# A change to a kernel

A Trainium2 kernel in Tile. Each change is traced through the code before it is run; then its result is given, and at the end why.

## The inputs

From the reference program:

~~~python
D_MODEL = 1024
BATCH = 1
SEQ = 4096
DEPTH = 1
DEC_BATCH = 1
DEC_SEQ = 32
PAST_LEN = 4096
CHUNK = 64
WINDOW = 128
D_MIX = D_MODEL
ATTN_WIDTH = D_MIX // 2
GLA_WIDTH = D_MIX - ATTN_WIDTH
HEAD_DIM = 64
N_HEADS = ATTN_WIDTH // HEAD_DIM
N_KV_HEADS = 2
GQA_GROUP = N_HEADS // N_KV_HEADS
ROT_DIM = HEAD_DIM // 4
ROPE_THETA = 500000.0
GLA_HEADS = 4
GLA_DV = GLA_WIDTH // GLA_HEADS
GLA_DK = GLA_DV // 2
GLA_RANK = 16
GATE_TAU = 16.0
NORM_EPS = 1e-6
IN_SIZES = (N_HEADS * HEAD_DIM, N_KV_HEADS * HEAD_DIM, N_KV_HEADS * HEAD_DIM, ATTN_WIDTH,
            GLA_HEADS * GLA_DK, GLA_HEADS * GLA_DK, GLA_WIDTH, GLA_WIDTH, GLA_RANK)
D_IN = sum(IN_SIZES)
kernel_name = 'hymba_swa_sink_gla_streaming_step'
_drawn_inputs = setup_inputs
def setup_inputs(seed: int = 0) -> dict:
    key = jax.random.key(seed)
    ks = jax.random.split(key, 13)
    nrm = jax.random.normal
    f32 = jnp.float32
    return {
        'x_prompt': nrm(ks[0], (BATCH, SEQ, D_MODEL), f32),
        'x_sample': nrm(ks[1], (DEC_BATCH, DEC_SEQ, D_MODEL), f32),
        'cache_k': nrm(ks[2], (DEPTH, DEC_BATCH, WINDOW, N_KV_HEADS, HEAD_DIM), f32),
        'cache_v': nrm(ks[3], (DEPTH, DEC_BATCH, WINDOW, N_KV_HEADS, HEAD_DIM), f32),
        'state_gla': 0.5 * nrm(ks[4], (DEPTH, DEC_BATCH, GLA_HEADS, GLA_DK, GLA_DV), f32),
        'norm_pre_w': 1.0 + 0.01 * nrm(ks[5], (DEPTH, D_MODEL), f32),
        'w_in': nrm(ks[6], (DEPTH, D_MODEL, D_IN), f32) * (D_MODEL ** -0.5),
        'attn_sinks': 0.5 * nrm(ks[7], (DEPTH, N_HEADS), f32),
        'w_gk_up': nrm(ks[8], (DEPTH, GLA_RANK, GLA_HEADS * GLA_DK), f32) * (GLA_RANK ** -0.5),
        'b_gk': 0.1 * nrm(ks[9], (DEPTH, GLA_HEADS * GLA_DK), f32),
        'gla_norm_w': 1.0 + 0.01 * nrm(ks[10], (DEPTH, GLA_DV), f32),
        'w_out': nrm(ks[11], (DEPTH, D_MIX, D_MODEL), f32) * (D_MIX ** -0.5),
        'norm_post_w': 1.0 + 0.01 * nrm(ks[12], (DEPTH, D_MODEL), f32),
    }
def setup_inputs(seed=0):
    import zlib
    import numpy as np
    out = dict(_drawn_inputs(seed))
    spreads = {}
    factors = {'norm_pre_w': 3.659,
     'attn_sinks': 64.0,
     'gla_norm_w': 38.265,
     'norm_post_w': 46.317,
     'cache_k': 8.0,
     'cache_v': 8.0,
     'state_gla': 3.75}
    for name, (base, spread) in spreads.items():
        noise = np.random.default_rng([zlib.crc32(name.encode()), seed]).standard_normal(out[name].shape)
        drawn = base * np.exp(spread * noise) if base else spread * noise
        out[name] = __import__('jax').numpy.asarray(drawn.astype(out[name].dtype))
    for name, factor in factors.items():
        out[name] = (out[name] * factor).astype(out[name].dtype)
    return out
~~~

## The kernel

This version passes the check below. Parts that the changes do not touch are left out, as marked.

~~~python
from contextlib import ExitStack
import concourse.bass as bass
import concourse.tile as tile
from concourse import mybir
from concourse.masks import make_identity
from concourse._compat import with_exitstack
F32 = mybir.dt.float32
BF16 = mybir.dt.bfloat16
U8 = mybir.dt.uint8
F32R = mybir.dt.float32r
I32 = mybir.dt.int32
AF = mybir.ActivationFunctionType
# ... lines 13 to 15 left out
DRAM = bass.MemoryType.DRAM
P = 128
D = 1024
KC = D // P
SEQ = 4096
NS = 32
TB = 256
# ... lines 23 to 53 left out
):
    nc = tc.nc
    T = SEQ + NS
    NBLK = SEQ // TB
    LAST = NBLK - 1
    SB = NBLK // 2
    XB = TB + NS
    GC = 260
    wp = ctx.enter_context(tc.tile_pool(name="wp", bufs=1))
    cp = ctx.enter_context(tc.tile_pool(name="cp", bufs=1))
    xp = ctx.enter_context(tc.tile_pool(name="xp", bufs=16))
    sp = ctx.enter_context(tc.tile_pool(name="sp", bufs=3))
    ep = ctx.enter_context(tc.tile_pool(name="ep", bufs=1))
    dp = ctx.enter_context(tc.tile_pool(name="dp", bufs=1, space=DRAM))
    pm = ctx.enter_context(tc.tile_pool(name="pm", bufs=4, space=PSUM))
    pc = ctx.enter_context(tc.tile_pool(name="pc", bufs=4, space=PSUM))
    mixg_d = dp.tile([512, T], F32, name="mixg_d")
    mixa_d = dp.tile([512, T], F32, name="mixa_d")
# ... lines 72 to 78 stand in the diff
    xss_d = dp.tile([8, P, 2 * NS], F32, name="xss_d")
    COMBOS = ("V11", "V12", "S1", "S2", "S3", "V22", "S4")
    w_ = lambda name, *ks: [f"w{8 * COMBOS.index(name) + k}" for k in ks]
    k_ = lambda *ks: [f"k{k}" for k in ks]
    RINGS = {
        "raw1": k_(*range(6)), "T1": k_(6, 7, 8, 9), "out1": k_(*range(10, 17)), "gts": k_(17), "wu": k_(18),
        "raw": k_(0, 1, 2, 3), "vg": k_(6, 7, 8, 9, 11, 16) + w_("S3", 1, 3), "dec": k_(12, 13, 14, 15),
        "qk": k_(4, 5) + w_("S3", 4, 5), "ea": k_(10) + w_("S3", 0), "og": w_("S3", 6, 7),
        "rst": w_("S3", 2), "ats": w_("S4", 0, 1), "F": w_("S4", *range(2, 8)), "smp": w_("V22", *range(8)), "pre": w_("V22", 0, 1, 2, 3), "pre2": w_("V22", 4, 5, 6, 7),
        "rs": k_(0, 1, 2, 3), "rows": k_(12, 13), "kb": k_(14, 15, 18), "vT": k_(4, 5), "q": k_(*range(6, 12)),
        "st3": k_(16, 17) + w_("S4", 7), "pp": w_("S3", *range(5)), "pT": w_("S3", 5, 6, 7) + w_("S4", 0, 1, 2),
        "v": w_("S4", 3, 4, 5), "vc": w_("S4", 6), "smp3": w_("V11", *range(7)),
        "raw4": k_(10, 11, 18, 12, 0), "T4": k_(13, 1, 2), "c4": k_(3, 4, 7, 9, 14), "xo4": k_(16, 17, 5, 15, 8), "junk": k_(6),
    }
    turn = {}
    def sl(ring, shape, name, dt=F32):
        i = turn[ring] = turn.get(ring, -1) + 1
        slot = RINGS[ring][i % len(RINGS[ring])]
        return wp.tile(shape, dt, name=name, tag=slot)
    def xt(shape, name, dt=F32R):
        return xp.tile(shape, dt, name=name, tag="x")
    def el_tile(i, shape, name, dt=F32):
        return ep.tile(shape, dt, name=name, tag=f"e{i}")
    def w_tile(slot, shape, name):
        return wp.tile(shape, F32R, name=name, tag=f"w{slot}")
    def mm_bank(name):
        return pm.tile([P, 512], F32, name=name, tag="mm")
    def ch_bank(name):
        return pc.tile([P, 512], F32, name=name, tag="ch")
    nc.scalar.preload_act_table_set("natural_log_exp_and_others")
    npre_sb = cp.tile([P, KC], F32, name="npre_sb")
    def rsqrt_mean(out, ssum, n, width, tag):
        rows, n_ = ssum.shape
        w_ = sp.tile([P, 4, width], F32, name=f"w_{tag}", tag=f"rw{width}", bufs=2)
        v, l, r0, q = [w_[:rows, j, :n_] for j in range(4)]
        nc.vector.tensor_scalar(v, ssum, 1.0 / n, EPS, op0=ALU.mult, op1=ALU.add)
        nc.scalar.activation(l, v, AF.Ln)
        nc.scalar.activation(r0, l, AF.Exp, scale=-0.5)
        nc.vector.tensor_tensor(q, r0, r0, op=ALU.mult)
        nc.vector.tensor_tensor(q, q, v, op=ALU.mult)
        nc.vector.tensor_scalar(q, q, -0.5, 1.5, op0=ALU.mult, op1=ALU.add)
        nc.vector.tensor_tensor(out, r0, q, op=ALU.mult)
# ... lines 121 to 123 left out
    def split_w(hi, lo, st, scale):
        nc.scalar.activation(hi, st, AF.Copy, scale=scale)
        nc.vector.scalar_tensor_tensor(lo, st, scale, hi.bitcast(F32), op0=ALU.mult, op1=ALU.subtract)
    W = {}
    def w_combo(name, k, n):
        base = 8 * COMBOS.index(name) + 2 * k
        W.setdefault(name, [None] * 4)[k] = hl = [w_tile(base + s, [P, n], f"{name}_{k}{'hl'[s]}") for s in range(2)]
        return hl
    def product(outs, name, x_, first):
        xh, xl = x_
        n = outs[0].shape[1]
        for j, o_ in enumerate(outs):
            for k in range(4):
                wh, wl = [t_[:, j * n : j * n + n] for t_ in W[name][k]]
# ... lines 138 to 169 stand in the diff
        sub = lambda a, b, nm: (lambda t_: (nc.vector.tensor_tensor(t_, a, b, op=ALU.subtract), t_)[1])(sl(ring, [P, 4, P], nm))
        t_ = {"A11": A11, "A12": A12, "A22": A22}
        t_["T1"] = sub(A21, A11, "T1")
        t_["T2"] = sub(A22, t_["T1"], "T2")
        t_["T3"] = sub(A22, A21, "T3")
        t_["T4"] = sub(A12, t_["T2"], "T4")
        for nm in order:
            hl = out[nm] = [xt([P, 4, P], nm + s) for s in "hl"]
            split(*hl, t_[nm], nc.gpsimd)
        return out
    ORDER = ("A11", "A12", "T2", "T3", "T1", "A22", "T4")
    def quarter(ring, src, t0):
        st = sl(ring, [P, 4, P], "xq")
        nc.sync.dma_start(st, src[:, t0 : t0 + P].rearrange("(c p) t -> p c t", p=P))
        return st
    def stacks(srcs, ring, slot):
        stk = el_tile(slot, [P, KC, P], "stk", F32R)
# ... lines 187 to 189 left out
        st = sl(ring, [P, KC, NS], "xs")
        for h in range(2):
            nc.sync.dma_start(st[:, 4 * h : 4 * h + 4], srcs[h][:, SEQ:T].rearrange("(c p) t -> p c t", p=P))
        split(stk[:, :, 0:NS], stk[:, :, NS : 2 * NS], st)
        d_ = sp.tile([P, 4, NS], F32, name="xd", tag="half", bufs=1)
# ... lines 195 to 197 left out
    def sample_rows(stk, std, ng, n):
        outs = {}
        for c_ in range(2):
            for j in range(ng):
                o_ = outs[c_, j] = mm_bank("pss")[:, :n]
                for k in range(KC):
                    x_ = std[:, k - 4] if c_ and k >= 4 else stk[:, k]
# ... lines 205 to 212 left out
    def w_rest(k, n, raw, sc, dst, eng):
        v11, v22, n2, v12 = raw
        nc.vector.scalar_tensor_tensor(n2, v11, sc(1, k), n2, op0=ALU.mult, op1=ALU.subtract)
        h, l = dst("S2", k)
        nc.scalar.activation(h, n2, AF.Copy, scale=-1.0)
        nc.vector.scalar_tensor_tensor(l, n2, -1.0, h.bitcast(F32), op0=ALU.mult, op1=ALU.subtract)
        yield
        nc.vector.tensor_tensor(v22, v22, n2, op=ALU.add)
        split(*dst("S3", k), v22, eng)
        yield
        nc.vector.scalar_tensor_tensor(v12, v12, sc(2, k), n2, op0=ALU.mult, op1=ALU.add)
        split(*dst("S4", k), v12, eng)
    def proj_T(ps, w_of, hs, ls, n):
        for k in range(KC):
            wh, wl = w_of(k)
            for i, (a, b) in enumerate(((wh, hs[k]), (wh, ls[k]), (wl, hs[k]))):
                nc.tensor.matmul(ps, a, b[:, :n], start=(k == 0 and i == 0), stop=(k == KC - 1 and i == 2))
            if k % 4 == 3:
                yield 12 * n / 2.4
    def proj_T2(ps, w_of, hs, ls):
        for k in range(KC):
            for j in range(2):
                wh, wl = w_of(k, j)
                for i, (a, b) in enumerate(((wh, hs[k]), (wh, ls[k]), (wl, hs[k]))):
                    nc.tensor.matmul(ps[:, j], a, b[:, :TB], start=(k == 0 and j == 0 and i == 0), stop=(k == KC - 1 and j == 1 and i == 2))
            if k % 2 == 1:
                yield 12 * TB / 2.4
    def row_scale(t0, n, dst):
        nc.sync.dma_start(dst[:, :n], rs_d[t0 : t0 + n].rearrange("t o -> o t").to_broadcast([P, n]))
    def silu_gate(x_, e):
        nc.scalar.activation(e, x_, AF.Exp, scale=-1.0)
        nc.scalar.activation(e, e, AF.Ln, bias=1.0)
# ... lines 245 to 268 stand in the diff
        def ld(i, j, k, slot_):
            kk = k + 4 * (j - 1)
            st = (ep if slot_[0] == "e" else wp).tile([P, 2, GC], F32, name="wst", tag=slot_)
            nc.sync.dma_start(st[:, :, :256], w_in[kk * P : kk * P + P, NA + 512 * i : NA + 512 * i + 512].rearrange("p (j n) -> p j n", j=2))
            nc.gpsimd.tensor_copy(st[:, :, 256:], lrs[:, kk, 8 * i - 8 : 8 * i].rearrange("p (j n) -> p j n", j=2))
            return st.rearrange("p j n -> p (j n)")
        sc = lambda j, k: npre_sb[:, k + 4 * j - 4 : k + 4 * j - 3]
        slot = lambda name, k, s_: f"w{8 * COMBOS.index(name) + 2 * k + s_}"
        raws = {}
        dst = lambda name, k: w_combo(name, k, 2 * GC)
        def std(k):
            sc1, sc2 = sc(1, k), sc(2, k)
            v11 = ld(1, 1, k, slot("S3", k, 0))
            v22 = ld(2, 2, k, slot("S4", k, 1))
            s1 = ld(2, 1, k, slot("S4", k, 0))
            split_w(*dst("V11", k), v11, sc1)
            nc.scalar.activation(v22, v22, AF.Copy, scale=sc2)
            nc.vector.scalar_tensor_tensor(s1, s1, sc1, v22, op0=ALU.mult, op1=ALU.add)
            split(*dst("S1", k), s1)
            split(*dst("V22", k), v22)
            raws[k] = (v11, v22, s1)
        def v12(k):
            raws[k] += (ld(1, 2, k, ("e0", "e1", "k17", "k18")[k]),)
            split_w(*dst("V12", k), raws[k][3], sc(2, k))
        V1["rest"] = lambda k: [None for _ in w_rest(k, 2 * GC, raws[k], sc, dst, None)]
        c = {}
        put = lambda nm, src, eng=None: c.update({nm: (lambda hl: (split(*hl, src, eng or nc.gpsimd), hl)[1])([xt([P, 4, P], nm + s) for s in "hl"])})
        h0, h1 = xT[0:512], xT[512:1024]
        A11 = quarter("raw1", h0, 0)
        nc.sync.dma_start(npre_sb, npre)
        nc.sync.dma_start(lrs, w_in[:, c0 + 1024 : c0 + 1040].rearrange("(c p) n -> p c n", p=P))
        put("A11", A11, nc.vector)
# ... lines 301 to 305 left out
        A12 = quarter("raw1", h1, 0)
        A22 = quarter("raw1", h1, P)
        put("A12", A12)
        D1, D2 = [sl("T1", [P, 4, P], f"D{i}") for i in (1, 2)]
        nc.vector.tensor_tensor(D1, A12, A11, op=ALU.subtract)
        nc.vector.tensor_tensor(D2, A22, A21, op=ALU.subtract)
        put("A22", A22)
# ... lines 313 to 316 left out
        V1["s"] = stacks((h0, h1), "raw1", 2)
        c["blk"] = 0
        return c
    def load1(blk):
        t0 = blk * TB
        q = [[None, None], [None, None]]
        for kh in range(2):
            for t in range(2):
                q[t][kh] = quarter("raw1", xT[512 * kh : 512 * kh + 512], t0 + t * P)
        if blk == 1:
            c = {}
            for t in range(2):
                d_ = sl("T1", [P, 4, P], f"D{t}")
                nc.vector.tensor_tensor(d_, q[t][1], q[t][0], op=ALU.subtract)
                for nm, s_ in ((f"A{t + 1}1", q[t][0]), (f"A{t + 1}2", q[t][1]), (f"D{t + 1}", d_)):
                    c[nm] = [xt([P, 4, P], nm + s) for s in "hl"]
                    split(*c[nm], s_, nc.gpsimd)
        else:
            c = combos(q, "T1", ORDER)
        c["blk"] = blk
        return c
    def out1(c, nm, t):
# ... lines 339 to 347 stand in the diff
            nc.scalar.copy(out1(c, "11", 0)[:, j], c["Y"][j])
        elif what == "P2":
            o_ = c["c11"]
            nc.vector.tensor_tensor(o_[:, j], c["X"][j], o_[:, j], op=ALU.add)
            if j:
                store1(o_, P, t0, False)
        elif what == "P6":
            nc.scalar.copy(out1(c, "21", 0)[:, j], c["Y"][j])
        elif what == "P5":
            o_ = out1(c, "22", 1)
            nc.scalar.copy(o_[:, j], c["Y"][j])
            nc.vector.tensor_tensor(o_[:, j], c["Z"][j], o_[:, j], op=ALU.add)
            if j:
                store1(o_, P, t0 + P, True)
        elif what == "P3":
            o_ = out1(c, "12", 1)
# ... lines 364 to 370 stand in the diff
                store1(o_, P, t0, True)
    def plain1(c, order):
        outs = {}
        for t, c_, j, k in order:
            if (t, c_, j) not in outs:
                outs[t, c_, j] = (mm_bank if (len(outs) // 4) % 2 == 0 else ch_bank)("ps0")[:, :GC]
            a = c[f"A{t + 1}1" if k < 4 else f"D{t + 1}" if c_ else f"A{t + 1}2"]
            w = W[(("V11", "V12"), ("S1", "V22"))[c_][k // 4]][k % 4]
            for i, (s_, hl) in enumerate(((0, 0), (0, 1), (1, 0))):
                nc.tensor.matmul(outs[t, c_, j], a[s_][:, k % 4], w[hl][:, j * GC : j * GC + GC], start=(k == 0 and i == 0), stop=(k == KC - 1 and i == 2))
            yield 3 * GC / 2.4
# ... lines 382 to 385 left out
                else:
                    nc.scalar.copy(o_[:, j], outs[t, c_, j])
                if j:
                    store1(o_, P, c["blk"] * TB + t * P, c_ == 1)
    def proj1(blk, c):
        if blk < 2:
            tcj = [(t, c_, j) for t in range(2) for c_ in range(2) for j in range(2)]
            yield from plain1(c, [q_ + (k,) for k in range(KC) for q_ in tcj] if blk == 0 else [q_ + (k,) for q_ in tcj for k in range(KC)])
# ... lines 394 to 412 stand in the diff
            z = sl("out1", [P, 2, GC], "zs")
            for j in range(2):
# ... lines 415 to 421 stand in the diff
        make_identity(nc, ident)
        gnw_sb = cp.tile([P, 1], F32, name="gnw_sb")
        nc.sync.dma_start(gnw_sb, gnw)
        bgk_sb = cp.tile([P, 2], F32, name="bgk_sb")
        nc.sync.dma_start(bgk_sb, bgk)
        msk = cp.tile([P, P], U8, name="msk")
        mski = sl("raw1", [P, P], "mski", I32)
        nc.sync.dma_start(mski, causal)
        nc.gpsimd.tensor_copy(msk, mski)
        ones_c = cp.tile([P, 1], F32, name="ones_c")
        nc.vector.memset(ones_c, 1.0)
        sk = cp.tile([P, 4], F32, name="sk")
        for e_ in range(2):
            nc.sync.dma_start(sk[64 * e_ : 64 * e_ + 64], sinks[:, e_ * 4 : e_ * 4 + 4].to_broadcast([64, 4]))
        nsk = cp.tile([P, 4], F32, name="nsk")
        nc.vector.tensor_scalar(nsk, sk, -1.0, None, op0=ALU.mult)
        G.update(ident=ident, gnw=gnw_sb, bgk=bgk_sb, msk=msk, ones=ones_c, sk=sk, nsk=nsk)
    def gla_consts():
        rst2 = sl("rst", [P, 2, 256], "rst")
        rst = rst2[:, 0].bitcast(BF16)
        nc.gpsimd.memset(rst, 1.0)
        nc.gpsimd.memset(rst.rearrange("p (s t) -> p s t", t=64)[:, :, 0:1], 0.0)
        wus = sl("raw", [16, 256], "wus")
        nc.sync.dma_start(wus, wup)
        wu = sl("wu", [80, 256], "wu", F32R)
        nc.gpsimd.memset(wu.bitcast(F32), 0.0)
        nc.scalar.activation(wu[0:16], wus, AF.Copy)
        nc.vector.tensor_tensor(wu[32:48], wus, wu[0:16].bitcast(F32), op=ALU.subtract)
        nc.scalar.activation(wu[64:80], wus, AF.Copy)
        gts = sl("gts", [80, 2, TB], "gts", F32R)
        nc.gpsimd.memset(gts.bitcast(F32), 0.0)
        G.update(rst=rst, wu=wu, R2=rst2[:, 1], gts=[gts[:, i] for i in range(2)], nb=0, nt=0)
    def gla_state():
        ats = G["ats"] = [sl("ats", [P, 2, 2, P], f"ats{i}") for i in range(2)]
        for t_ in ats:
# ... lines 457 to 459 left out
    def t_weights(key, slots, cols):
        w = W[key] = [None] * KC
        def part(k):
            st = sl("raw", [P, 512], "wst")
            nc.sync.dma_start(st, w_in[k * P : (k + 1) * P, cols : cols + 512])
            w[k] = [w_tile(s_, [P, 512], f"{key}{k}{'hl'[i]}") for i, s_ in enumerate(slots(k))]
# ... lines 466 to 471 left out
    def load2(blk):
        nt = XB if blk == SB else TB
        t0 = blk * TB
        hs, ls = [], []
        for h in range(4):
            src = xT[256 * h : 256 * h + 256].rearrange("(c p) t -> p c t", p=P)
            hl = [xt([P, 2, XB], "gx" + s) for s in "hl"]
            for a_, n, t1 in ((0, TB, t0), (TB, NS, SEQ))[: 2 if nt == XB else 1]:
# ... lines 480 to 482 left out
            for s_, t_ in enumerate(hl):
                t_ = t_.bitcast(F32)
                nc.sync.dma_start(xs_d[blk * 8 + 2 * h + s_].rearrange("p (c t) -> p c t", c=2), t_[:, :, :TB])
                if nt == XB:
                    nc.sync.dma_start(xss_d[2 * h + s_].rearrange("p (c t) -> p c t", c=2), t_[:, :, TB:])
            hs += [hl[0][:, c] for c in range(2)]
            ls += [hl[1][:, c] for c in range(2)]
        cs = []
# ... lines 491 to 504 stand in the diff
                    nc.gpsimd.memset(tv, 0.0)
                for t_, d_ in ((tv, vl_d), (tg, gl_d)):
                    nc.sync.dma_start(t_[:pt].rearrange("p j n -> p (j n)"), d_[t0 + i * P : t0 + i * P + pt])
                c["v"].append(tv)
                c["g"].append(tg[:pt])
            cs.append(c)
        return dict(hs=hs, ls=ls, cs=cs)
    def decay(c, wait=12500):
        key, n = c["key"], c["n"]
        ntl, pt = max(1, n // P), min(n, P)
        smp = key == "s"
        gt = G["gts"][G["nb"] % 2]
        G["nb"] += 1
        yield wait
# ... lines 519 to 528 stand in the diff
        yield 4000
        pu = ch_bank("psu").rearrange("p (c t) -> p c t", t=TB)
        ta, tb = [sp.tile([P, 2, NS], F32, name=nm + "s", tag=nm + "s", bufs=1) if smp else sl("dec", [P, 2, TB], nm) for nm in ("ta", "tb")]
        for j in range(2):
            nc.tensor.matmul(pu[:, j, :n], G["wu"][:, j * P : (j + 1) * P], gt[:, :n], start=True, stop=True)
        for j in range(2):
            nc.scalar.activation(ta[:, j], pu[:, j, :n], AF.Abs, bias=G["bgk"][:, j : j + 1])
            nc.vector.tensor_scalar(tb[:, j], pu[:, j, :n], G["bgk"][:, j : j + 1], 0.0, op0=ALU.add, op1=ALU.min)
# ... lines 537 to 539 left out
        cm = sp.tile([P, 2, 2], F32, name="cm", tag="cm", bufs=2)
        if n == TB:
            nc.vector.tensor_tensor_scan(ta.rearrange("p a t -> p (a t)"), G["rst"], tb.rearrange("p a t -> p (a t)"), 0.0, op0=ALU.mult, op1=ALU.add)
# ... lines 543 to 546 left out
        else:
            for j in range(2):
                nc.vector.tensor_tensor_scan(ta[:, j], G["rst"][:, 1 : 1 + n], tb[:, j], 0.0, op0=ALU.mult, op1=ALU.add)
            nc.vector.memset(cm, 0.0)
        fm = sp.tile([P, 2, 2], F32, name="fm", tag="fm", bufs=3)
# ... lines 552 to 554 left out
        el = sp.tile([P, 2, 2], F32, name="el", tag="el", bufs=3)
        for i in range(ntl):
            nc.vector.tensor_copy(el[:, :, i], tb[:, :, i * P + pt - 1])
        rb = c["R"].unsqueeze(1).to_broadcast([P, 2, n])
        nc.gpsimd.tensor_tensor(tb, tb, rb, op=ALU.mult)
# ... lines 560 to 571 left out
    def mix(c):
        key, t0, n, qf, kf, fm, el = [c[k] for k in ("key", "t0", "n", "q", "k", "fm", "el")]
        ident = G["ident"]
        smp = key == "s"
        ntl, pt = max(1, n // P), min(n, P)
# ... lines 577 to 603 left out
        def outputs(i, at, kn):
# ... lines 605 to 621 left out
            for p_ in range(2):
                for e_, r_ in enumerate(halves):
                    nc.tensor.matmul(po[e_][:pt, p_], qf[r_, p_, tw], Sm[r_, p_], start=False, stop=(p_ == 1), skip_group_check=True)
            og = sl("smp" if smp else "og", [P, 512], "og")[:pt]
            for e_ in range(2):
                nc.scalar.activation(og.rearrange("p (a b e) -> p b a e", a=2, b=2)[:, e_], po[e_][:pt], AF.Square)
            s4 = sp.tile([P, 4], F32, name="s4", tag="s4", bufs=2)[:pt]
            nc.vector.tensor_reduce(s4, og.rearrange("p (h e) -> p h e", h=4), axis=AX.X, op=ALU.add)
            rh = sp.tile([P, 4], F32, name="rh", tag="rh", bufs=2)[:pt]
            rsqrt_mean(rh, s4, P, 4, "h")
            nc.vector.tensor_scalar(rh, rh, c["rc"][:pt, i : i + 1], None, op0=ALU.mult)
            for h in range(4):
                nc.vector.scalar_tensor_tensor(og[:, h * P : (h + 1) * P], po[h % 2][:pt, h // 2], rh[:, h : h + 1],
                                               sg[:, h // 2, h % 2 * P : h % 2 * P + P], op0=ALU.mult, op1=ALU.mult)
            return og
        G["ne"] = G.get("ne", 0) + 1
        mx = sp.tile([P, 4, NS], F32, name="mxs", tag="half", bufs=1) if smp else el_tile(G["ne"] % 2, [P, 4, TB], "mxg")
        def mixT(i, og):
            px = ch_bank("px").rearrange("p (h t) -> p h t", t=P)
            for h in range(4):
                nc.tensor.transpose(px[:, h, :pt], og[:, h * P : (h + 1) * P], ident[:pt, :pt])
            nc.scalar.copy(mx[:, :, i * P : i * P + pt], px[:, :, :pt])
        yield 2500
        a0 = scores(0)
        yield 3000
        if ntl == 2:
            a1 = scores(1)
            yield 2600
        o0 = outputs(0, *a0)
# ... lines 651 to 659 stand in the diff
        if smp:
            nc.sync.dma_start(nss, G["s"])
        elif c["blk"] == LAST:
            nc.sync.dma_start(nsp, G["p"])
    def proj2(blk, ld):
        hs, ls, cs = ld["hs"], ld["ls"], ld["cs"]
        last = blk == SB
        if blk == 0:
            gla_state()
        if blk < LAST:
            for c in NXT["c"]["cs"]:
                launch("d" if c["key"] == "p" else "s", decay(c))
        def qk_tile(c, nm):
            if nm not in c:
                c[nm] = sp.tile([P, 2, NS], F32, name=nm + "s", tag=nm + "s", bufs=1) if c["key"] == "s" else sl("qk", [P, 2, TB], nm + "f")
            return c[nm]
        sgT = el_tile(2, [P, 4, TB], "sgT")
        sgs = sp.tile([P, 4, NS], F32, name="sgs", tag="sgs", bufs=1) if last else None
        def use_qk(nm, c2, src, c):
            m = src.shape[1]
            nc.vector.scalar_tensor_tensor(qk_tile(c, nm)[:, c2 : c2 + m], src, 0.125 if nm == "q" else 1.0,
                                           c["tb" if nm == "q" else "ta"][:, c2 : c2 + m], op0=ALU.mult, op1=ALU.mult)
        def use_g(j, src, c):
            m, n = src.shape[1], c["n"]
            xa = (sgs if c["key"] == "s" else sgT)[:, j : j + m, :n]
            nc.vector.tensor_tensor(xa, src, c["R"].unsqueeze(1).to_broadcast([P, m, n]), op=ALU.mult)
            e = sp.tile([P, 1, NS], F32, name="eas", tag="raws", bufs=2) if n < P else sl("ea", [P, 2, TB], "ea")[:, :m, :n]
            silu_gate(xa, e)
        groups = [("qk", 2 * j, lambda c2, src, c, nm=nm: use_qk(nm, c2, src, c)) for j, nm in enumerate("qk")]
        gates = [("ga", 2 * j, lambda c2, src, c, j=j: use_g(2 * j + c2, src, c)) for j in range(2)]
        for key, cc, use in gates + groups if blk == 0 else groups + gates:
            w = W[key]
            if last:
                for c2 in range(2):
                    ps = mm_bank("psb")
# ... lines 695 to 700 left out
            else:
                ps = mm_bank("psb").rearrange("p (c t) -> p c t", t=TB)
# ... lines 703 to 742 left out
    def proj3(blk, loaded):
        hs, ls = loaded
        last = blk == SB
        cs = [dict(key="p", t0=blk * TB, n=TB, off=0, blk=blk, q=[])]
# ... lines 747 to 799 left out
        def vtransp(c):
            n, smp = c["n"], c["key"] == "s"
            ntl, pt = max(1, n // P), min(n, P)
# ... lines 803 to 823 left out
        for pair in (kvs, *qs_):
            if last:
                for key, cc, use in pair:
                    w = W[key]
                    ps = mm_bank("psa")
# ... lines 829 to 831 left out
            else:
                w = W[pair[0][0]]
                ps = mm_bank("psa").rearrange("p (c t) -> p c t", t=TB)
# ... lines 835 to 849 left out
    def attn_chain(c):
        key, t0, n, blk, kb = c["key"], c["t0"], c["n"], c["blk"], c["kb"]
        ident, sk = G["ident"], G["sk"]
        smp = key == "s"
        ntl, nu, pt = max(1, n // P), min(2, (n + 63) // 64), min(n, P)
# ... lines 855 to 864 left out
        bank = lambda nm: (ch_bank if OUT["on"] else mm_bank)(nm)
# ... lines 866 to 870 left out
        def scores(i):
# ... lines 872 to 874 left out
            for u in range(nu):
                k0, nk, _, _ = parts(i, u)
# ... lines 877 to 896 left out
            for u in range(nu):
                _, nk, tile_, _ = parts(i, u)
# ... lines 899 to 905 left out
            for g in range(2):
                for b in range(2):
                    for u in range(nu):
                        _, nk, tile_, _ = parts(i, u)
# ... lines 910 to 916 left out
        def transp(i, pps):
# ... lines 918 to 921 left out
            for u in us + ["c"]:
                ps = bank("ppT").rearrange("p (g b t) -> p g b t", g=2, b=2)
# ... lines 924 to 984 left out
    OUT = dict(on=False)
    wo_d = dp.tile([len(COMBOS) * 8, P, 512], F32, name="wo_d")
    def weights4_make(k):
        done = []
        def ld(i, j):
            st = sl("pre", [P, 512], "wst")
            kk = k + 4 * (j - 1)
            nc.sync.dma_start(st, w_out[kk * P : kk * P + P, 512 * (i - 1) : 512 * i])
            return st
        def flush():
            for name, hl in done:
                for s_ in range(2):
                    nc.sync.dma_start(wo_d[8 * COMBOS.index(name) + 2 * k + s_], hl[s_].bitcast(F32))
            done.clear()
        def dst(name, k_):
            flush()
            hl = [sl("pre2", [P, 512], "wo", F32R) for _ in range(2)]
            done.append((name, hl))
            return hl
        v11, v22, s1 = ld(1, 1), ld(2, 2), ld(2, 1)
        split_w(*dst("V11", k), v11, 1.0)
        nc.scalar.activation(v22, v22, AF.Copy, scale=G["gnw"])
        yield
        nc.vector.tensor_tensor(s1, s1, v22, op=ALU.add)
        split(*dst("S1", k), s1)
        yield
        split(*dst("V22", k), v22)
        yield
        v12 = ld(1, 2)
        split_w(*dst("V12", k), v12, G["gnw"])
# ... lines 1015 to 1020 stand in the diff
                nc.sync.dma_start(t_.bitcast(F32), wo_d[8 * COMBOS.index(name) + 2 * k + s_])
        return [lambda k=k: part(k) for k in range(4)]
    def load_npw():
        npw = OUT["npw"] = el_tile(2, [P, D], "npw")
        nc.sync.dma_start(npw, npost.to_broadcast([P, D]))
    def load4(blk):
        t0 = blk * TB
        q = [[None, None], [None, None]]
        srcs = (mixa_d, mixg_d)
        for t, kh in ((0, 0), (0, 1), (1, 0), (1, 1)) if blk == 0 else ((0, 0), (1, 0), (1, 1), (0, 1)):
            q[t][kh] = quarter("raw4", srcs[kh], t0 + t * P)
        if blk == 0:
            c = {}
            for t in range(2):
                d_ = xt([P, 4, P], f"D{t}", F32)
                nc.vector.tensor_tensor(d_, q[t][1], q[t][0], op=ALU.subtract)
                for nm, s_ in ((f"A{t + 1}1", q[t][0]), (f"A{t + 1}2", q[t][1]), (f"D{t + 1}", d_)):
                    c[nm] = [xt([P, 4, P], nm + s) for s in "hl"]
                    split(*c[nm], s_, nc.gpsimd)
        else:
            c = combos(q, "T4", ORDER)
        c["blk"] = blk
        return c
    def post(cts, pt, r0):
        xo = [sl("xo4", [P, 512], "xo")[:pt] for _ in range(2)]
        for g in range(2):
            nc.sync.dma_start(xo[g], x[r0 : r0 + pt, 512 * g : 512 * g + 512])
        s2 = sp.tile([P, 2], F32, name="s2", tag="s2", bufs=2)[:pt]
        yw = []
        for g, (ct, sb) in enumerate(cts):
            junk = sl("junk", [P, 512], "junk", BF16)[:pt]
            nc.scalar.activation(junk, ct[:pt], AF.Square, accum_out=s2[:, g : g + 1])
            o_ = ct[:pt] if sb else sl("c4", [P, 512], "yw")[:pt]
            nc.vector.tensor_tensor(o_, ct[:pt], OUT["npw"][:pt, 512 * g : 512 * g + 512], op=ALU.mult)
            yw.append(o_)
        sm = sp.tile([P, 1], F32, name="sm", tag="sm", bufs=2)[:pt]
        nc.vector.tensor_tensor(sm, s2[:, 0:1], s2[:, 1:2], op=ALU.add)
        rp = sp.tile([P, 1], F32, name="rp", tag="rp", bufs=2)[:pt]
        rsqrt_mean(rp, sm, D, 1, "p")
        for g in range(2):
            nc.vector.scalar_tensor_tensor(xo[g], yw[g], rp, xo[g], op0=ALU.mult, op1=ALU.add)
            nc.sync.dma_start(y[r0 : r0 + pt, 512 * g : 512 * g + 512], xo[g])
    def ev4(c, what, j):
        t0 = c["blk"] * TB
        new = lambda nm: c.setdefault(nm, sl("c4", [P, 512], nm))
        if what == "P1":
            nc.scalar.copy(new("c11"), c["Y"][0])
        elif what == "P2":
            nc.vector.tensor_tensor(c["c11"], c["X"][0], c["c11"], op=ALU.add)
        elif what == "P6":
            nc.scalar.copy(new("c21"), c["Y"][0])
        elif what == "P5":
            o_ = new("c22")
            nc.scalar.copy(o_, c["Y"][0])
# ... lines 1075 to 1081 stand in the diff
        if blk == 0:
            outs = {}
            for c_ in range(2):
                for t in range(2):
                    o_ = outs[t, c_] = mm_bank("ps0")
                    for h in range(2):
                        name = (("V11", "V12"), ("S1", "V22"))[c_][h]
                        a = c[f"A{t + 1}1" if h == 0 else f"D{t + 1}" if c_ else f"A{t + 1}2"]
                        for t_, _ in product([o_], name, a, h == 0):
                            yield t_
                    if c_ and t == 0:
                        OUT["s"] = stacks((mixa_d, mixg_d), "T4", 0)
# ... lines 1094 to 1103 stand in the diff
        for c_ in range(2):
            z, tmp = [sl("c4", [P, 512], nm) for nm in ("zs", "zt")]
# ... lines 1106 to 1112 stand in the diff
            phases.append((ld, pj, b))
            if b == (1 if pj is proj1 else 0) and pj_s is not None:
                phases.append((None, pj_s, None))
    with tc.manual_schedule(engines={mybir.EngineType.PE}):
        now = 0.0
        lanes = {"p": [], "s": [], "d": []}
        due = dict.fromkeys(lanes, 0.0)
        NXT = {}
        def launch(l_, ch):
            if not lanes[l_]:
                due[l_] = now
            lanes[l_].append(ch)
        def stage_due():
            ready = [l_ for l_ in lanes if lanes[l_] and due[l_] <= now]
            return min(ready, key=lambda l_: due[l_]) if ready else None
        def run_stage(l_):
            want = next(lanes[l_][0], None)
            if want is None:
                lanes[l_].pop(0)
            else:
# ... lines 1133 to 1138 stand in the diff
            todo, after, per = [], 0, 1
            if (pj, b) == (proj1, 0):
                todo, after = [], 0
            if (pj, b) == (proj1, 1):
# ... lines 1143 to 1151 stand in the diff
                todo, after, per = w3, 8, 2
            if (pj, b) == (proj3, LAST - 1):
                todo = weights4("V11") + weights4("V12")
            if (pj, b) == (proj3, LAST):
                todo, after = [load_npw] + weights4("S2"), 4
            if (pj, b) == (proj4, 0):
                todo, per = weights4("S3") + weights4("S4"), 4
            if ld is not None:
                later = [p for p in phases[s_ + 1 :] if p[0] is not None]
                NXT["c"] = later[0][0](later[0][2]) if later else None
            steps = 0
            fl = pj(b, cur)
            while True:
                l_ = stage_due()
                if l_ is not None:
                    run_stage(l_)
                    continue
                want = next(fl, None)
                if want is None:
# ... lines 1171 to 1173 left out
                for _ in range(per if steps > after else 0):
                    if todo and not (OUT["on"] and lanes["p"]):
                        (todo.pop(0) or int)()
            while todo:
                (todo.pop(0) or int)()
            if (pj, b) == (proj3, LAST):
                for part in weights4("S1") + weights4("V22"):
# ... lines 1181 to 1186 left out
def _consts(np):
    T = SEQ + NS
# ... lines 1189 to 1256 left out
~~~

## The check

Each version is built for the chip and then run in the instruction-level simulator with its race detector on. The run must end, and the outputs must be finite and agree with the reference within bounds. A version can fail by a data race, a semaphore race, a deadlock, NaN or inf, wrong values, a read of memory that it has not written, or a refusal by the build. The simulator fills memory that was never written with NaN and refuses most reads of bytes that still belong to an earlier tile. Tile gives a tile its slot at its first write; tiles of one tag take their slots in the order in which the code first writes them, while other ready work may be reordered; a deadlock over slots is found when the kernel is built.

## Change 1, to the kernel above

~~~diff
--- before.py
+++ after.py
@@ -72,7 +72,6 @@
     rs_d = dp.tile([T, 1], F32, name="rs_d")
     vl_d = dp.tile([T, 2 * GC], F32, name="vl_d")
     gl_d = dp.tile([T, 2 * GC], F32, name="gl_d")
-    lr_d = dp.tile([T, 16], F32, name="lr_d")
     sg_d = dp.tile([NBLK, P, 4 * TB], F32, name="sg_d")
     sgs_d = dp.tile([P, 4 * NS], F32, name="sgs_d")
     xs_d = dp.tile([NBLK * 8, P, 2 * TB], F32, name="xs_d")
@@ -138,32 +137,24 @@
                 for i, (a, b) in enumerate(((xh, wh), (xh, wl), (xl, wh))):
                     nc.tensor.matmul(o_, a[:, k], b, start=(first and k == 0 and i == 0), stop=(k == 3 and i == 2), skip_group_check=True)
             yield 12 * n / 2.4, j
-    def stage_a(c, ng, n, ev):
-        c["Y"] = [mm_bank("psY")[:, :n] for _ in range(ng)]
-        for t_, j in product(c["Y"], "V11", c["A11"], True):
-            ev(c, "P1", j)
+    def one_of_seven(c, what, ng, n, ev):
+        bank, name, x_, new = {"P1": ("Y", "V11", "A11", mm_bank), "P2": ("X", "V12", "A12", ch_bank), "P6": ("Y", "S2", "T2", None),
+                               "P7": ("Z", "S3", "T3", ch_bank), "P5": ("Y", "S1", "T1", None), "P3": ("Y", "S4", "A22", None),
+                               "P4": ("Z", "V22", "T4", None)}[what]
+        if new:
+            c[bank] = [new("ps" + bank)[:, :n] for _ in range(ng)]
+        for t_, j in product(c[bank], name, c[x_], new is not None):
+            ev(c, what, j)
             yield t_
-        c["X"] = [ch_bank("psX")[:, :n] for _ in range(ng)]
-        for t_, j in product(c["X"], "V12", c["A12"], True):
-            ev(c, "P2", j)
-            yield t_
-    def stage_b(c, ng, n, ev):
-        for t_, j in product(c["Y"], "S2", c["T2"], False):
-            ev(c, "P6", j)
-            yield t_
-        c["Z"] = [ch_bank("psZ")[:, :n] for _ in range(ng)]
-        for t_, j in product(c["Z"], "S3", c["T3"], True):
-            yield t_
-        for t_, j in product(c["Y"], "S1", c["T1"], False):
-            ev(c, "P5", j)
-            yield t_
-    def stage_c(c, ng, n, ev):
-        for t_, j in product(c["Y"], "S4", c["A22"], False):
-            ev(c, "P3", j)
-            yield t_
-        for t_, j in product(c["Z"], "V22", c["T4"], False):
-            ev(c, "P4", j)
-            yield t_
+    def strassen(c, nxt, ng, n, ev):
+        for what in ("P6", "P7", "N1", "P5", "N2", "P3", "P4"):
+            if what[0] == "P":
+                yield from one_of_seven(c, what, ng, n, ev)
+            elif nxt is not None:
+                yield from one_of_seven(nxt, "P" + what[1], ng, n, ev)
+    def first_two(c, ng, n, ev):
+        for what in ("P1", "P2"):
+            yield from one_of_seven(c, what, ng, n, ev)
     def combos(q, ring, order):
         (A11, A12), (A21, A22) = q
         out = {}
@@ -245,24 +236,27 @@
         nc.scalar.activation(e, e, AF.Exp, scale=-1.0)
         nc.gpsimd.tensor_tensor(x_, x_, e, op=ALU.mult)
     V1 = {}
+    rs_all = cp.tile([P, NBLK * TB // P + 1], F32, name="rs_all")
+    def norms(t0, ntl):
+        return rs_all[:, t0 // P : t0 // P + ntl]
     def norm_load(b):
         t0, n = (SEQ, NS) if b is None else (b * TB, TB)
         xns = []
         for i in range(max(1, n // P)):
-            V1["nx"] = V1.get("nx", 0) + 1
-            xns.append(el_tile(V1["nx"] % 2, [P, D], "xn")[: min(n, P)])
-            nc.sync.dma_start(xns[-1], x[t0 + i * P : t0 + i * P + min(n, P)])
+            for h in range(2):
+                xns.append(sl("raw1", [P, 512], "xn")[: min(n, P)])
+                nc.sync.dma_start(xns[-1], x[t0 + i * P : t0 + i * P + min(n, P), 512 * h : 512 * h + 512])
         V1["xn"] = (t0, xns)
     def norm_make():
         t0, xns = V1["xn"]
-        ntl, pt = len(xns), xns[0].shape[0]
-        ss = sp.tile([P, 2], F32, name="ss", tag="ss", bufs=2)
+        ntl, pt = len(xns) // 2, xns[0].shape[0]
+        ss = sp.tile([P, 3, 2], F32, name="ss", tag="ss", bufs=2)[:pt]
         for i, xn in enumerate(xns):
-            nc.scalar.activation(xn, xn, AF.Square, accum_out=ss[:pt, i : i + 1])
-        rs = sp.tile([P, 2], F32, name="rs", tag="rs", bufs=2)
-        rsqrt_mean(rs[:pt, :ntl], ss[:pt, :ntl], D, 2, "x")
-        for i in range(ntl):
-            nc.sync.dma_start(rs_d[t0 + i * P : t0 + i * P + pt], rs[:pt, i : i + 1])
+            nc.scalar.activation(xn, xn, AF.Square, accum_out=ss[:, i % 2, i // 2 : i // 2 + 1])
+        nc.vector.tensor_tensor(ss[:, 2, :ntl], ss[:, 0, :ntl], ss[:, 1, :ntl], op=ALU.add)
+        rs = norms(t0, ntl)[:pt]
+        rsqrt_mean(rs, ss[:, 2, :ntl], D, 2, "x")
+        nc.sync.dma_start(rs_d[t0 : t0 + ntl * pt].rearrange("(i p) o -> p (i o)", p=pt), rs)
     def start1():
         lrs = V1["lrs"] = sp.tile([P, KC, 16], F32, name="lrs", tag="sgs", bufs=1)
         c0 = NA + 512
@@ -339,9 +333,6 @@
         return c.setdefault("c" + nm, sl("out1", [P, 2, GC], "c" + nm)) if "c" + nm not in c else c["c" + nm]
     def store1(ct, pt, r0, gate):
         nc.sync.dma_start((gl_d if gate else vl_d)[r0 : r0 + pt], ct[:pt].rearrange("p j n -> p (j n)"))
-        lr = sp.tile([P, 2, 4], F32, name="lr", tag="lr", bufs=2)[:pt]
-        nc.gpsimd.tensor_copy(lr, ct[:pt, :, 256:])
-        nc.sync.dma_start(lr_d[r0 : r0 + pt, 8 if gate else 0 : 16 if gate else 8], lr.rearrange("p j n -> p (j n)"))
     def ev1(c, what, j):
         t0 = c["blk"] * TB
         if what == "P1":
@@ -364,7 +355,7 @@
             nc.scalar.copy(o_[:, j], c["Y"][j])
             if j:
                 store1(o_, P, t0 + P, False)
-        else:
+        elif what == "P4":
             o_ = c["c21"]
             nc.vector.tensor_tensor(o_[:, j], c["Z"][j], o_[:, j], op=ALU.add)
             if j:
@@ -394,19 +385,19 @@
             if blk:
                 norm_load(None)
             return
-        norms = {2: [0, 1], LAST: [LAST - 1, LAST]}.get(blk, [blk - 1])
-        norm_load(norms[0])
-        yield from stage_b(c, 2, GC, ev1)
-        if len(norms) > 1:
-            norm_make()
-            norm_load(norms[1])
-        if blk < LAST:
-            yield from stage_a(NXT["c"], 2, GC, ev1)
-        else:
-            gla_consts()
-            launch("d", decay(NXT["c"]["cs"][0], 0))
-        norm_make()
-        yield from stage_c(c, 2, GC, ev1)
+        todo = {2: [0, 1], LAST: [LAST - 1, LAST]}.get(blk, [blk - 1])
+        norm_load(todo[0])
+        for i, t_ in enumerate(strassen(c, NXT["c"] if blk < LAST else None, 2, GC, ev1)):
+            yield t_
+            if i == 4:
+                norm_make()
+                if len(todo) > 1:
+                    norm_load(todo[1])
+                if blk == LAST:
+                    gla_consts()
+                    launch("d", decay(NXT["c"]["cs"][0], 0))
+            if i == 9 and len(todo) > 1:
+                norm_make()
     def proj1_s(_, c):
         outs = yield from sample_rows(*V1["s"], 2, GC)
         for c_ in range(2):
@@ -415,7 +406,7 @@
                 unstack(z[:NS, j], sl("out1", [P, GC], "zt")[:NS], outs[c_, j])
             store1(z, NS, SEQ, c_ == 1)
         norm_make()
-        yield from stage_a(c, 2, GC, ev1)
+        yield from first_two(c, 2, GC, ev1)
     G = {}
     def consts():
         ident = cp.tile([P, P], F32, name="ident")
@@ -491,14 +482,10 @@
         for key, t0, n in [("p", t0, TB)] + ([("s", SEQ, NS)] if blk == SB else []):
             ntl, pt = max(1, n // P), min(n, P)
             ring = "vg" if key == "p" else "smp"
-            c = dict(key=key, t0=t0, n=n, blk=blk, v=[], g=[], gl=[])
+            c = dict(key=key, t0=t0, n=n, blk=blk, v=[], g=[])
             c["R"] = sp.tile([P, n], F32, name="R" + key, tag="R" + key, bufs=2 if key == "p" else 1)
             row_scale(t0, n, c["R"])
-            c["rc"] = sp.tile([P, 2], F32, name="rc", tag="rc", bufs=4)
-            for i in range(ntl):
-                nc.sync.dma_start(c["rc"][:pt, i : i + 1], rs_d[t0 + i * P : t0 + i * P + pt])
-                c["gl"].append(sp.tile([P, 16], F32, name="gl", tag="gl", bufs=4)[:pt])
-                nc.sync.dma_start(c["gl"][-1], lr_d[t0 + i * P : t0 + i * P + pt])
+            c["rc"] = norms(t0, ntl)
             for i in range(ntl):
                 tv, tg = [sl(ring, [P, 2, GC], nm) for nm in ("vf", "xg")]
                 if pt < P:
@@ -519,10 +506,14 @@
         pt_ = ch_bank("pgl")
         nrc = sp.tile([P, 2], F32, name="nrc", tag="nrc", bufs=2)
         nc.gpsimd.tensor_scalar(nrc[:pt, :ntl], c["rc"][:pt, :ntl], -1.0, None, op0=ALU.mult)
+        gls = []
         for i in range(ntl):
-            nc.gpsimd.tensor_scalar(c["gl"][i], c["gl"][i], c["rc"][:pt, i : i + 1], None, op0=ALU.mult)
+            gl = sp.tile([P, 2, 2, 4], F32, name="gl", tag="gl", bufs=4)[:pt]
+            for h, t_ in enumerate((c["v"][i], c["g"][i])):
+                nc.gpsimd.tensor_scalar(gl[:, h], t_[:pt, :, 256:], c["rc"][:pt, i : i + 1], None, op0=ALU.mult)
+            gls.append(gl.rearrange("p h j n -> p (h j n)"))
         for i in range(ntl):
-            nc.tensor.transpose(pt_[:16, i * P : i * P + pt], c["gl"][i], G["ident"][:pt, :pt])
+            nc.tensor.transpose(pt_[:16, i * P : i * P + pt], gls[i], G["ident"][:pt, :pt])
         nc.scalar.activation(gt[0:16, :n], pt_[:16, :n], AF.Copy)
         nc.scalar.activation(gt[32:48, :n], pt_[:16, :n], AF.Copy)
         nc.vector.tensor_tensor(gt[64:80, :n], pt_[:16, :n], gt[0:16, :n].bitcast(F32), op=ALU.subtract)
@@ -651,9 +642,9 @@
         yield 3400
         if ntl == 2:
             o1 = outputs(1, *a1)
-        yield 2600
+        yield 4600
         mixT(0, o0)
-        yield 2600
+        yield 3600
         if ntl == 2:
             mixT(1, o1)
         nc.sync.dma_start(mixg_d[:, t0 : t0 + n].rearrange("(c p) t -> p c t", p=P), mx[:, :, :n])
@@ -1015,6 +1006,7 @@
         yield
         yield from w_rest(k, 512, (v11, v22, s1, v12), lambda j, k_: G["gnw"] if j == 2 else 1.0, dst, None)
         flush()
+        yield
     def weights4(name):
         def part(k):
             for s_, t_ in enumerate(w_combo(name, k, 512)):
@@ -1075,7 +1067,7 @@
             nc.vector.tensor_tensor(o_, c["Z"][0], o_, op=ALU.add)
         elif what == "P3":
             post([(c["Y"][0], False), (c["c22"], True)], P, t0 + P)
-        else:
+        elif what == "P4":
             nc.vector.tensor_tensor(c["c21"], c["Z"][0], c["c21"], op=ALU.add)
             post([(c["c11"], True), (c["c21"], True)], P, t0)
     def proj4(blk, c):
@@ -1094,10 +1086,7 @@
                     if c_:
                         post([(outs[t, 0], False), (o_, False)], P, t * P)
         else:
-            yield from stage_b(c, 1, 512, ev4)
-            if blk < LAST:
-                yield from stage_a(NXT["c"], 1, 512, ev4)
-            yield from stage_c(c, 1, 512, ev4)
+            yield from strassen(c, NXT["c"], 1, 512, ev4)
     def proj4_s(_, c):
         outs = yield from sample_rows(*OUT["s"], 1, 512)
         cts = []
@@ -1106,7 +1095,7 @@
             unstack(z[:NS], tmp[:NS], outs[c_, 0])
             cts.append((z, True))
         post(cts, NS, SEQ)
-        yield from stage_a(c, 1, 512, ev4)
+        yield from first_two(c, 1, 512, ev4)
     phases = []
     for ld, pj, pj_s in ((load1, proj1, proj1_s), (load2, proj2, None), (load3, proj3, None), (load4, proj4, proj4_s)):
         for b in range(NBLK):
@@ -1133,6 +1122,8 @@
                 due[l_] += want
         NXT["c"] = start1()
         consts()
+        gen = (None for k in range(4) for _ in weights4_make(k))
+        made = dict.fromkeys(range(1, 7), 4)
         wq_early, w3 = weights3()
         for s_, (ld, pj, b) in enumerate(phases):
             cur = NXT["c"]
@@ -1143,9 +1134,8 @@
                 todo = [t_ for k in range(4) for t_ in [None] * 7 + [lambda k=k: V1["rest"](k)]]
             if (pj, b) == (proj1, LAST):
                 todo, per = weights2(), 2
-            if pj is proj2 and 2 <= b < 6:
-                gen = weights4_make(b - 2)
-                todo, after = [lambda: next(gen, None)] * 9, 6
+            if pj is proj2 and b in made:
+                todo = ([None] * 3 + [lambda: next(gen, None)]) * made[b]
             if (pj, b) == (proj2, LAST - 1):
                 todo, after = wq_early, 4
             if (pj, b) == (proj2, LAST):
~~~

### Trace

1. Hunks in order.
- `lr_d` dropped from DRAM.
- `stage_a/b/c` become `one_of_seven`, `strassen`, `first_two`; banks Y on pm (4), X and Z on pc (4).
- `rs_all`, [P, 33] F32 in cp, replaces the per-call `rs`; `norm_load` moves from e0/e1 to ring "raw1" (k0 to k5) in half rows; `ss` becomes [P, 3, 2].
- `store1` no longer writes the low-rank columns to `lr_d`.
- `ev1`/`ev4`: `else` becomes `elif what == "P4"`.
- `proj1` schedules norms by yield index; `proj1_s`, `proj4`, `proj4_s` use the new generators.
- `load2` takes `rc` from `rs_all`; `decay` builds `gl` from `v` and `g`.
- `mix` waits are longer.
- `weights4_make` gains a last `yield`; one `gen` over all k is stepped by `made`.

2. PSUM banks. The order is now P6, P7, N1, P5, N2, P3, P4. At N1 `c["Y"]` holds two mm banks, and the next block's `[new("ps" + bank)...]` takes the other two. The preceding block's Y ended at its P3, so four suffice. On pc, Z holds two from P7, and N2 takes two for X; the block's own X was last read by P2's evacuation one phase earlier. The start flag is `new is not None`: true for P1, P2, P7 and false for the rest, as each bank needs. P7 now calls `ev`, and the `elif what == "P4"` lines make that call fall through in the last branch. Closed.

3. Norm arithmetic. For 256 rows `xns` has four tiles, index 2·tile + half. The accumulators go to `ss[:, i % 2, i // 2]`, so half and tile are placed correctly and both operands of the `tensor_tensor` are written. For the sample rows there are two tiles of 32 rows, ntl = 1, and the column is 4096 // 128 = 32, the last of 33. The store `"(i p) o -> p (i o)"` sends rs[p, i] to row t0 + i·pt + p. Whether the builder groups i with the unit dimension o is not shown; nothing is rested on it.

4. Is every column of `rs_all` written before use? Block 1 loads the sample norms and `proj1_s` makes them. Block 2 does 0 and 1, blocks 3 to 14 do blk − 1, and block 15 does 14 and 15. With nxt None there are five products of two yields, indices 0 to 9, and the code after `yield t_` at i = 9 runs when the driver asks for one more item. With nxt there are 14 yields. All 33 columns are written before block 2 of the second pass needs any.

5. Could slot sharing in block 15 deadlock? `norm_load(15)` takes raw1 slots at i = 4, and then `gla_consts` writes `wus` in ring "raw" (k0 to k3). `wus` may wait for the Square of an xn tile that is emitted at i = 9. That Square takes its data from a DMA, not from PE. `decay` with wait 0 transposes first and then has `yield 4000` before the matmul on `wu`, about three steps of 1300 ns. The body of the second weights' generator is left out, so its target slots cannot be followed. No cycle is visible in the printed lines.

6. `gl`: the old columns 0:8 came from v and 8:16 from the gate tensor. The new tile [pt, 2, 2, 4] is filled with h = 0 from `c["v"]` and h = 1 from `c["g"]`, and its flattening (h j n) gives the same order. GpSimd reads and writes SBUF only, which the Trainium skill's page "GPSIMD Engine Reference" allows. `t_[:pt, :, 256:]` is [pt, 2, 4] against `gl[:, h]` [pt, 2, 4]. The bytes come from `vl_d`/`gl_d`, whose rows hold all 2·260 columns. Closed.

7. `weights4_make` steps. How many items does one k yield? After scaling v22: 1. After S1: 2. After V22: 3. After V12: 4. `w_rest` has two bare `yield` lines: 5 and 6. The new `yield` after `flush()`: 7. So `gen = (None for k in range(4) for _ in weights4_make(k))` has 28 items, and the complete work of k = 3, its flush included, is reached only by the 28th `next`.

8. How many `next` calls are made? `made = dict.fromkeys(range(1, 7), 4)` has keys 1, 2, 3, 4, 5, 6, each 4. In proj2 block b, `todo = ([None] * 3 + [lambda: next(gen, None)]) * made[b]` is 16 entries with 4 lambdas. `while todo: (todo.pop(0) or int)()` drains any left over, but adds none. Total 6 · 4 = 24.
- Block 1: items 1 to 4 (k = 0 through V12).
- Block 2: items 5 to 8; item 7 flushes k = 0, and item 8 begins k = 1.
- Block 4: ends at item 16, k = 2 second item.
- Block 6: items 21 to 24; item 21 ends k = 2, and 22, 23, 24 are k = 3 items 1, 2, 3.
The old lines gave each k nine calls against six yields, which ran each generator to its end.

9. Does another line call `next(gen, None)`? The hunk adds `gen` and `made`, and the one printed user is the proj2 branch. No changed line near the driver's end touches either name, and the omitted lines there are unchanged. The shortfall of four stands.

10. What is missing in `wo_d`? For k = 3, item 24 stops after `split(*dst("V22", k), v22)`. `dst` calls `flush()` before each new pair, so V11 and S1 of k = 3 have been stored (the S1 pair by the call for V22). The V22 pair sits in `done` and is never flushed; V12, S2, S3 and S4 of k = 3 are never formed. Ten of the 56 pages `wo_d[8 * COMBOS.index(name) + 2 * k + s_]` have no writer.

11. Who reads them? `weights4(name)` loops `for k in range(4)` and does `nc.sync.dma_start(t_.bitcast(F32), wo_d[...])`. At (proj3, LAST − 1) `todo = weights4("V11") + weights4("V12")`, so V12 at k = 3, pages 14 and 15, is read first, with no earlier write. `wo_d` as a tile has other writes; the bytes of those pages are simply unwritten, and the simulator's fill there is NaN. The next use is proj4 block 0, where the V12 product runs with k = 3.

12. `mix` waits of 4600 and 3600 shift PE order for the transposes; og, px and mx keep their rings and their readers. No fault found there.

13. Forecast. The shortfall of 24 steps against 28 holds on every schedule, because it is a count in the build's Python and not timing. The first thing met would be the read of never-written `wo_d` pages in proj3's weight loads; NaN in the output is its consequence and ranks behind. The slot question of step 5 and the rearrange of step 3 rank as possible only.

Verdict before the run: it reads memory that it has not written, or goes out of bounds (chance of passing: 4 in 100).

### Result

The version deadlocked.

~~~text
DeadlockException: Deadlock detected!
Tile xo_19156 (needed by I-19158, InstDMACopy from kernel.py::1039) is waiting for a slot of tag 'k16' of pool 'wp' (bufs=1); all of that tag's slots are held by xo_18962.
Tile xq_19227 (needed by I-19228, InstDMACopy from kernel.py::174) is waiting for a slot of tag 'k12' of pool 'wp' (bufs=1); all of that tag's slots are held by xq_19032.
Tile xo_19195 (needed by I-19197, InstDMACopy from kernel.py::1039) is waiting for a slot of tag 'k17' of pool 'wp' (bufs=1); all of that tag's slots are held by xo_18963.
Tile xo_19196 (needed by I-19198, InstDMACopy from kernel.py::1039) is waiting for a slot of tag 'k5' of pool 'wp' (bufs=1); all of that tag's slots are held by xo_19002.
Tile xq_19416 (needed by I-19417, InstDMACopy from kernel.py::174) is waiting for a slot of tag 'k10' of pool 'wp' (bufs=1); all of that tag's slots are held by xq_19221.
Tile xo_19348 (needed by I-19350, InstDMACopy from kernel.py::1039) is waiting for a slot of tag 'k15' of pool 'wp' (bufs=1); all of that tag's slots are held by xo_19003.
Tile xq_19414 (needed by I-19415, InstDMACopy from kernel.py::174) is waiting for a slot of tag 'k0' of pool 'wp' (bufs=1); all of that tag's slots are held by xq_19034.
Tile c22_18933 (needed by I-18934, InstTensorCopy from kernel.py::1066) is waiting for a slot of tag 'k3' of pool 'wp' (bufs=1); all of that tag's slots are held by c11_18726.
Tile xo_19349 (needed by I-19351, InstDMACopy from kernel.py::1039) is waiting for a slot of tag 'k8' of pool 'wp' (bufs=1); all of that tag's slots are held by xo_19155.
Tile T4_19042 (needed by I-19043, InstTensorTensor from kernel.py::161) is waiting for a slot of tag 'k1' of pool 'wp' (bufs=1); all of that tag's slots are held by T1_19036.
Tile xq_19420 (needed by I-19421, InstDMACopy from kernel.py::174) is waiting for a slot of tag 'k18' of pool 'wp' (bufs=1); all of that tag's slots are held by xq_19225.
[cut]
~~~

## Trying a fix

`c22_18933`, written at line 1066 in P5, waits for tag k3, which `c11_18726` holds. Ring `c4` has five slots and each steady block takes four tiles. The new order `"P6", "P7", "N1", "P5"` in `strassen` makes them c21(b), c11(b+1), c22(b), yw(b). Counting c11(b) as m gives c22(b-1) m+1, yw(b-1) m+2, c21(b) m+3, c11(b+1) m+4, c22(b) m+5: the slot of c11(b). That tile lives until P4's `post`; P4 follows P3 on PE, and P3 must wait for the c22 copy out of Y. The waiting xo, xq and T4 tiles are likely consequences; the list is cut. A repair must keep c22 off c11's slot. Splitting the five slots does so without new memory. Separately, trace steps 7 to 11 show a 24-of-28 shortfall, also mended.

~~~diff
--- before.py
+++ after.py
@@ -88,5 +88,5 @@
         "st3": k_(16, 17) + w_("S4", 7), "pp": w_("S3", *range(5)), "pT": w_("S3", 5, 6, 7) + w_("S4", 0, 1, 2),
         "v": w_("S4", 3, 4, 5), "vc": w_("S4", 6), "smp3": w_("V11", *range(7)),
-        "raw4": k_(10, 11, 18, 12, 0), "T4": k_(13, 1, 2), "c4": k_(3, 4, 7, 9, 14), "xo4": k_(16, 17, 5, 15, 8), "junk": k_(6),
+        "raw4": k_(10, 11, 18, 12, 0), "T4": k_(13, 1, 2), "c4": k_(3, 4, 7), "c11": k_(9, 14), "xo4": k_(16, 17, 5, 15, 8), "junk": k_(6),
     }
     turn = {}
@@ -1055,5 +1055,5 @@
     def ev4(c, what, j):
         t0 = c["blk"] * TB
-        new = lambda nm: c.setdefault(nm, sl("c4", [P, 512], nm))
+        new = lambda nm: c.setdefault(nm, sl("c11" if nm == "c11" else "c4", [P, 512], nm))
         if what == "P1":
             nc.scalar.copy(new("c11"), c["Y"][0])
@@ -1092,5 +1092,5 @@
         cts = []
         for c_ in range(2):
-            z, tmp = [sl("c4", [P, 512], nm) for nm in ("zs", "zt")]
+            z, tmp = [sl(r_, [P, 512], nm) for r_, nm in (("c11", "zs"), ("c4", "zt"))]
             unstack(z[:NS], tmp[:NS], outs[c_, 0])
             cts.append((z, True))
@@ -1124,5 +1124,5 @@
         consts()
         gen = (None for k in range(4) for _ in weights4_make(k))
-        made = dict.fromkeys(range(1, 7), 4)
+        made = dict.fromkeys(range(1, 7), 5)
         wq_early, w3 = weights3()
         for s_, (ld, pj, b) in enumerate(phases):
~~~

With two slots, c11(b+1) waits only for c11(b-1); with three, c21, c22 and yw each follow their own predecessor from block b-1. The sample pass keeps both `z` tiles in `c11`, so `tmp` cannot wait on a live `z`. Space is unchanged. Six blocks of five calls make 30, enough for 28 items, and finish before block 7 loads the sample tiles into the shared V22 slots. Left-out lines remain the risk, with another hidden slot cycle or race possible. Chance of passing: 80 in 100.

The patched version passed the check.

The run confirms that the split of `c4` and the calls raised to 30 pass together; nothing was run on a chip. It tests no hunk alone, so that 24 calls would have failed is counted, not shown. The patch cures the slot cycle, keeps the new product order and gives up no part of the change. That the other listed waits are consequences rests partly on left-out lines.

## Why change 1 failed

The rule is the check's: a slot comes at first write, and one tag's tiles are first written in code order. In the old order the tile five takes after c11(b) was yw(b), of the same block, at P3. It could wait for P4's `post`, because P4 on PE accumulates onto `c["Z"]`, not Y. For the second fault: a page of `wo_d` must be written before `weights4` reads it.

On a chip. The build stops while the instructions are being ordered, so no program exists and nothing reaches a chip.

The trace in hindsight. No step visited ring `"c4"`. Step 1 describes `one_of_seven` and `strassen` by banks only, and step 2 closed the reordering after counting PSUM banks, without asking where the evacuations write. `new = lambda nm: c.setdefault(nm, sl("c4", [P, 512], nm))` and the ring were printed, so numbering the takes through block 2 would have shown the clash.

Steps 7 to 11 count correctly. That shortfall is real in the code but no run reached it, and step 13 ranked it first wrongly, since the build stops earlier. The patched version makes 6 · 5 = 30 calls for the 28 items; the last two find `gen` exhausted and do nothing.

To carry over. When products are reordered, number the takes of every ring their evacuations write to, through two steady blocks, and check whether a tile lands on the slot of one whose last reader needs a product that PE reaches only after a product that waits for the new tile's write. A wait for a later reader is harmless where nothing that this reader needs, an earlier product in PE's fixed order included, waits for that write, as with yw in the old order.
